# A change to a kernel

A Trainium2 kernel in raw Bass. Each change is traced through the code before it is run; then its result is given, and at the end why.

## The inputs

From the reference program:

~~~python
D_MODEL = 1024
BATCH = 1
SEQ = 512
DEPTH = 1
N_META = 16
SSM_WIDTH = D_MODEL // 2
SSM_GROUP = 16
SSM_GROUPS = SSM_WIDTH // SSM_GROUP
SSM_STATE = 64
MLSTM_WIDTH = D_MODEL // 2
MLSTM_HEADS = 4
MLSTM_HEAD_DIM = MLSTM_WIDTH // MLSTM_HEADS
MLSTM_CHUNK = 64
QK_CONV = 4
FFN_DIM = 2816
FFN_CONV = 3
NORM_EPS = 1e-6
PAD_LOG_INPUT_GATE = -1e4
IN_WIDTHS = (SSM_WIDTH, MLSTM_WIDTH, MLSTM_WIDTH, MLSTM_WIDTH, MLSTM_WIDTH, MLSTM_HEADS, MLSTM_HEADS, D_MODEL, D_MODEL)
IN_SPLITS = tuple(int(s) for s in np.cumsum(IN_WIDTHS)[:-1])
N_IN = int(sum(IN_WIDTHS))
HEAD_DIM = 64
N_HEADS = D_MODEL // HEAD_DIM
N_MOBA = N_HEADS // 4
N_FOX = (N_HEADS - N_MOBA) // 2
N_DIL = N_HEADS - N_MOBA - N_FOX
N_ALIBI = N_MOBA + N_DIL
MOBA_BLOCK = 256
MOBA_TOPK = 3
MOBA_QCHUNK = 32
FOX_QBLOCK = 128
DIL_PAIRS = ((128, 1), (512, 4), (2048, 16))
DIL_BLOCK = 128
D_FF = 4 * D_MODEL
QKV_COLS = 3 * D_MODEL
FOX_GATE_COLS = N_FOX * HEAD_DIM
W_MOBA = N_MOBA * HEAD_DIM
EPS = 1e-6
def setup_inputs(seed=0):
    out = dict(first_inputs(seed))
    for name, value in second_inputs(seed + 1).items():
        if name != "x":
            out[name + "_2"] = value
    return out
def setup_inputs(seed=0):
    import zlib
    import numpy as np
    out = dict(_drawn_inputs(seed))
    spreads = {}
    factors = {'g_mix_post': 3.292,
     'ssm_lambda_re': 8.0,
     'b_qk_conv': 4.444,
     'g_head_norm': 3.896,
     'g_ffn_pre': 3.214,
     'g_ffn_post': 4.757,
     'b_ffn_conv': 4.746,
     'attn_norm_2': 5.109,
     'b_forget_2': 3.489,
     'q_gain_2': 8.0,
     'k_gain_2': 8.0,
     'out_gain_2': 6.346,
     'mlp_norm_2': 4.356}
    for name, (base, spread) in spreads.items():
        noise = np.random.default_rng([zlib.crc32(name.encode()), seed]).standard_normal(out[name].shape)
        drawn = base * np.exp(spread * noise) if base else spread * noise
        out[name] = __import__('jax').numpy.asarray(drawn.astype(out[name].dtype))
    for name, factor in factors.items():
        out[name] = (out[name] * factor).astype(out[name].dtype)
    return out
~~~

## The kernel

This version passes the check below. Parts that the changes do not touch are left out, as marked.

~~~python
import math
from contextlib import contextmanager
import concourse.bass as bass
import numpy as np
from concourse import mybir
P = 128
D_MODEL = 1024
KT = D_MODEL // P
SEQ, META = 512, 16
T1 = SEQ + META
HALF = T1 // 2
SSM_W, SSM_GROUP, SSM_STATE = 512, 16, 64
PAIRS = SSM_W // SSM_GROUP // 2
CT = SSM_W // P
STEP = 4
CHUNKS = T1 // STEP
SEG = CHUNKS // 2
# ... lines 18 to 20 left out
N_MOBA, N_FOX = 4, 6
# ... lines 22 to 24 left out
RING = 4
PRE, POST = (0, 2, 4, 5), (1, 3)
GROUPS = ((0, 256), (256, 640), (640, 1024))
FOX_TILES = (2, 3, 4)
# ... lines 29 to 38 stand in the diff
U_MERGE = U_GLU + 2
U_OUT = U_MERGE + KT
# ... lines 41 to 74 left out
    def do(self, ins, sem=None):
        sem = sem or self.steps
        ins.then_inc(sem, 1)
        self.n[sem.name] = self.n.get(sem.name, 0) + 1
        self.last = (sem, self.value(sem))
    def fence(self):
        if self.last is not None:
            self.eng.wait_ge(*self.last)
    @contextmanager
    def loop(self, trips, per_trip):
        before = dict(self.n)
# ... lines 86 to 90 left out
        for sem, k in per_trip.items():
# ... lines 92 to 99 left out
def build(nc, w_units, x_t, cols_in, consts_in, sel_in, ssm_b_in, ssm_c_in, alibi_in, dil_in, out):
# ... lines 101 to 108 left out
        at = place[0]
        place[0] += size
        return at
    def at(name, shape, where, dt=fp32):
        return nc.alloc_sbuf_tensor_at(name, [P] + shape, dt, offset=where)
# ... lines 114 to 120 left out
    Z2 = region(tile528)
    sq = [fixed(f"sq{j}", [T1]) for j in range(2)]
    acc = fixed("acc", [T1])
    rs = fixed("rs", [T1])
    consts = fixed("consts", [5, P])
    ident, ones, blk64, mask_st, mask_qk = (consts[:, j, :] for j in range(5))
# ... lines 127 to 132 left out
    R = region(16 * T1 * 4 + 3 * 4 * T1 * 4)
    assert place[0] <= nc.sbuf_usable_end, (place[0], nc.sbuf_usable_end)
    x = at("x", [KT, T1], Zx)
    qk = at("qk", [2 * HEADS1, T1], Zx)
# ... lines 137 to 144 stand in the diff
    ysum = at("y_sum", [KT, T1], Z2)
    u = at("u", [CT, 4, CHUNKS], Zu)
    ya = at("y_a", [CT, T1], Zu)
    Wm = at("w_mlstm", [1360], Zu)
    num = at("num", [T1], Zu + 5440)
    b_pow = [at("b_pow0", [2, PAIRS * 32], Zv), at("b_pow1", [2, PAIRS * 32], Zv + 4096),
             at("b_pow2", [2, PAIRS * 32], Z2 + 12608), at("b_pow3", [2, PAIRS * 32], Z2 + 8512)]
    vs = at("v_tok", [5, 512], Zv)
    eye32 = at("eye32", [32], Zv + 8192)
# ... lines 154 to 164 stand in the diff
    yalo = at("ya_lo", [CT, T1], R + 24 * T1 * 4, f32r)
    fahi = at("ffn_hi", [KT, SEQ], R, f32r)
    falo = at("ffn_lo", [KT, SEQ], R + 16384, f32r)
    gp = [at(f"gate_pad{j}", [T1 + 2], R + 32768 + 2144 * j) for j in range(2)]
# ... lines 169 to 194 left out
    PS = nc.alloc_psum_tensor("ps", [P, 8, 512], fp32)
    sems = {}
    def sem(name):
        if name not in sems:
            sems[name] = nc.alloc_semaphore(name)
        return sems[name]
    raw_in = [sem(f"raw_in{j}") for j in range(RING)]
    hi_ready, lo_ready = sem("hi_ready"), sem("lo_ready")
    unit_done, evacuated = sem("unit_done"), sem("evacuated")
    act_steps, dve_steps, pool_steps = sem("act_steps"), sem("dve_steps"), sem("pool_steps")
    SLOTS = ("t", "f", "s", "c", "e1", "e2", "th", "k", "ca", "rho", "dt", "phi", "cm1", "sphi", "den", "em1", "cphi",
             "r", "nr", "ni", "r2", "p2r", "p2i", "ar", "r4", "zr", "zi", "p4r", "p4i")
    def sm(name):
        j = PAIRS * SLOTS.index("ni" if name == "ai" else name)
        return small[:, j:j + PAIRS]
# ... lines 210 to 214 left out
    def pair(slot):
        return PS[:, 2 * slot:2 * slot + 2, 0:HALF]
    def two(t):
        return t.rearrange("p (a b) -> p a b", a=2)
    def f32(t):
        return t.bitcast(fp32)
    S_OFF = [0, 528, 928, 1200, 1344]
    S_LEN = [T1 - P * j for j in range(5)]
    QB = [(0, 0), (2, 0), (0, 128), (1, 0)]
    block = nc.Block()
    with block as block:
        @block.sync
        def _(sp):
            sp.dma_start(cols[:, :], cols_in).then_inc(sem("cols_in"), 16)
            for n in range(RING):
                sp.dma_start(raw[:, n, :], w_units[n]).then_inc(raw_in[n], 16)
# ... lines 231 to 239 stand in the diff
                sp.dma_start(raw[:, j, :], w_units[bass.ds(r + s, 1), :, :].rearrange("a p c -> p (a c)")
                             if not isinstance(r, int) else w_units[r + s]).then_inc(raw_in[j], 16)
            trips = (UNITS - RING) // RING
            with sp.Fori(0, trips) as i:
# ... lines 244 to 247 left out
            for m in range(KT):
                sp.wait_ge(sem("out_ready"), m + 1)
                sp.dma_start(out[:, m * SEQ:(m + 1) * SEQ], ot[m % 2][:, :]).then_inc(sem(f"out_done{m % 2}"), 16)
            for j in range(2):
                sp.wait_ge(sem(f"out_done{j}"), 16 * KT // 2)
        @block.scalar
        def _(act):
# ... lines 255 to 281 left out
                act.wait_ge(sem("ms_ready"), norm + 1)
                A.do(dn.activation(acc[:, 0:n], rs[:, 0:n], ACT.Abs_reciprocal_sqrt), sem("rsqrt_ready"))
            for j, m0 in enumerate(X_PARTS[:-1]):
                m1 = X_PARTS[j + 1]
# ... lines 286 to 290 left out
                act.wait_ge(sem("lam_dve"), 1)
# ... lines 292 to 297 left out
            for m in range(KT):
                if m in X_PARTS:
                    act.wait_ge(sem(f"x_in{X_PARTS.index(m)}"), 16)
# ... lines 301 to 306 left out
            def gate_rows():
                act.wait_ge(evacuated, U_GATES + 1)
                A.do(dn.activation(acc[0:4, :], acc[0:4, :], ACT.Identity, bias=col("b_f", 0, 1, 0, 4)), sem("gate_z"))
                act.wait_ge(sem("gate_abs"), 1)
                A.do(dn.activation(sq[1][0:4, :], sq[1][0:4, :], ACT.Exp))
# ... lines 312 to 322 stand in the diff
                else:
                    act.wait_ge(sem("tap_added"), 3 * m)
                if m >= 2:
                    act.wait_ge(sem("qk_ready"), m - 1)
                src = qk[:, m, :]
# ... lines 328 to 333 left out
            def mlstm_weights(h):
# ... lines 335 to 339 left out
                A.do(dn.activation(two(sq[1][:, :]), PS[:, 6:8, 0:HALF], ACT.Exp, scale=-2.0), sem("bc_done"))
                act.wait_ge(sem("r2c_ready"), 1)
                if h == 0:
                    act.wait_ge(sem("ya_lo"), CT)
# ... lines 344 to 355 left out
            def mlstm_num(h):
# ... lines 357 to 359 left out
                A.do(dn.activation(two(acc[:, :]), PS[:, 6:8, 0:HALF], ACT.Square), sem("densq_ready"))
                A.do(dn.activation(two(num[:, :]), PS[:, 4:6, 0:HALF], ACT.Copy))
                A.do(dn.activation(two(sq[0][:, :]), PS[:, 4:6, 0:HALF], ACT.Square), sem("numsq_ready"))
            def mlstm_out(h):
                act.wait_ge(sem("z_ready"), h + 1)
                A.do(dn.activation(sq[1][:, :], acc[:, :], ACT.Abs_reciprocal_sqrt), sem("sd_ready"))
                act.wait_ge(sem("yb_pre"), h + 1)
                A.do(dn.activation(ybhi[:, h, :], num[:, :], ACT.Copy), sem("yb_hi"))
            for n in range(U_GLU):
                split_hi(n + LOOK)
                if n == 0:
                    rsqrt(0, T1)
# ... lines 372 to 393 stand in the diff
                        conv_taps(m)
                    if m:
                        act.wait_ge(sem("tap_added"), 3 * m)
                        A.do(dn.activation(qk[:, m - 1, :], cv[(m - 1) % 2][:, :], ACT.Silu), sem("qk_ready"))
                if n == GATE_AFTER:
                    act.wait_ge(sem("r2_mm"), 1)
# ... lines 400 to 429 stand in the diff
                    A.do(dn.activation(og[:, j, :], og[:, j, :], ACT.Sigmoid), sem("og_ready"))
                    act.wait_ge(sem("ya_ready"), 4)
                    act.wait_ge(sem("y_mm"), 4)
                    A.do(dn.activation(yahi[:, j, :], ya[:, j, :], ACT.Copy), sem("ya_hi"))
                if n >= U_GA - 1:
                    h, k = divmod(n - (U_GA - 1), 4)
                    if n >= U_GA:
                        act.wait_ge(evacuated, n + 1)
                        A.do(dn.activation(G[:, n - U_GA, :], G[:, n - U_GA, :], ACT.Sigmoid), sem("g_ready"))
# ... lines 439 to 443 left out
            for m in range(CT):
# ... lines 445 to 448 left out
                A.do(dn.activation(two(sq[m % 2][:, :]), view, ACT.Sigmoid), evacuated if m % 2 else sem("glu_sg"))
            for m in range(CT):
                act.wait_ge(sem("ya2_pre"), m + 1)
                A.do(dn.activation(yahi[:, m, :], ya[:, m, :], ACT.Copy), sem("ya2_hi"))
# ... lines 453 to 470 left out
            def ffn_hi(f, rf, fl, rfl):
                act.wait_ge(sem("fa_pre"), rf + (f + 1))
                dst = fahi[:, fl, :] if isinstance(rfl, int) else fahi[:, bass.ds(rfl + fl, 1), :].rearrange("p a b -> p (a b)")
# ... lines 474 to 673 left out
        def _(dve):
            Dv = Order(dve, dve_steps)
            v = nc.vector
            M, A_, S_ = ALU.mult, ALU.add, ALU.subtract
# ... lines 678 to 684 left out
            def tt(o, a, b, op, s=None):
                Dv.do(v.tensor_tensor(o, a, b, op), s)
# ... lines 687 to 698 left out
                ts(shape(rs), sums, 1.0 / D_MODEL, EPS, M, A_, sem("ms_ready"))
# ... lines 700 to 760 left out
            def discretise_3():
# ... lines 762 to 776 left out
                tt(sm("p4r"), sm("e1"), sm("e2"), S_, sem("lam_dve"))
            for m in range(KT):
                dve.wait_ge(sem("h1_hi"), m + 1)
                stt(hlo[:, m, :], x[:, m, :], col("g_mix_pre", m), f32(hhi[:, m, :]), M, S_, sem("h1_lo"))
# ... lines 781 to 785 left out
            Dv.do(v.tensor_reduce(eye32[:, :], ident.rearrange("p (g c) -> p c g", g=4), AX.X, A_))
            Dv.fence()
# ... lines 788 to 809 stand in the diff
                stt(sq[1][0:4, :], acc[0:4, :], -1.0, acc[0:4, :], M, ALU.min, sem("gate_abs"))
                ts(ii, ii, col("b_i", 0, 1, 0, 4), None, A_)
# ... lines 812 to 824 left out
                Dv.fence()
                tt(rows[0:4, :], acc[0:4, :], lf, S_)
# ... lines 827 to 842 stand in the diff
                        dve.wait_ge(sem("y_mm"), t - 1)
                Dv.fence()
                tt(m0, er, pr, M)
                tt(m1, ei, pi, M)
                tt(m2, ei, pr, M)
                tt(m3, er, pi, M, sem("e_used") if sg else None)
                Dv.fence()
                tt(m0, m0, m1, A_)
                tt(m2, m2, m3, S_)
                Dv.fence()
                for g in range(4):
                    decay = sm("r4")[:, 4 * t + g:4 * t + g + 1].to_broadcast([P, SEG])
# ... lines 855 to 870 stand in the diff
                sc = P ** -0.5
                stt(two(Wm[:, 0:T1]), PS[:, 6:8, 0:HALF], sc, two(Wm[:, 0:T1]), M, M)
# ... lines 873 to 876 left out
            def mlstm_den(h):
                dve.wait_ge(sem("densq_ready"), h + 1)
                Dv.fence()
                tt(acc[:, :], acc[:, :], sq[1][:, :], ALU.max, sem("den_used"))
                Dv.fence()
                ts(acc[:, :], acc[:, :], EPS, 1e-36, M, A_)
            def mlstm_out(h):
                dve.wait_ge(sem("ss_mm"), h + 1)
                Dv.fence()
                stt(two(acc[:, :]), PS[:, 4:6, 0:HALF], 1.0 / P, two(acc[:, :]), M, A_, sem("z_ready"))
# ... lines 887 to 893 left out
                stt(num[:, :], num[:, :], col("g_head", h), og[:, h, :], M, M, sem("yb_pre"))
# ... lines 895 to 913 stand in the diff
                    tt(two(qk[:, n - U_Q, :]), pair(s), two(rs[:, :]), M, evacuated)
                elif n < U_O:
# ... lines 916 to 918 left out
                    if j == 3:
                        dve.wait_ge(sem("vt_mm"), 1)
# ... lines 921 to 927 left out
                if n == 1:
# ... lines 929 to 931 left out
                    b_step(0)
                if 2 <= n <= STEP:
                    b_step(n - 1)
# ... lines 935 to 941 stand in the diff
                    tt(yalo[:, j, :], ya[:, j, :], f32(yahi[:, j, :]), S_, sem("ya_lo"))
                if n >= U_GA - 1:
                    h, k = divmod(n - (U_GA - 1), 4)
                    if h < HEADS1:
                        (lambda h: None, mlstm_probs, mlstm_den, mlstm_out)[k](h)
            for n in range(U_GLU, U_MERGE):
                split_lo(n + LOOK)
            for m in range(CT):
# ... lines 950 to 955 left out
                tt(ya[:, m, :], ya[:, m, :], sq[m % 2][:, :], M, sem("ya2_pre"))
            for m in range(CT):
                dve.wait_ge(sem("ya2_hi"), m + 1)
                tt(yalo[:, m, :], ya[:, m, :], f32(yahi[:, m, :]), S_, sem("ya2_lo"))
# ... lines 960 to 1303 left out
        def _(pool):
            Po = Order(pool, pool_steps)
            g = nc.gpsimd
            g_ts = g.tensor_scalar
            M, A_, S_ = ALU.mult, ALU.add, ALU.subtract
            def tt(o, a, b, op, s=None):
                Po.do(g.tensor_tensor(o, a, b, op), s)
            def post_norm(norm, n):
                for m in range(1, KT - 1):
# ... lines 1313 to 1331 stand in the diff
                tt(t4[2], pr[:, :, 0:k], bi, M)
# ... lines 1333 to 1353 stand in the diff
                    pool.wait_ge(sem("tap_ready"), 3 * m + k)
                    Po.fence()
                    tt(cv[m % 2][:, k:T1], cv[m % 2][:, k:T1], sq[k % 2][:, 0:T1 - k], A_, sem("tap_added"))
                if m == 4:
                    pool.wait_ge(sem("k_mm"), 1)
                    Po.do(g.memset(vs[:, 4, :], 0.0), sem("vz"))
            pool.wait_ge(sem("ya_lo"), CT)
            Po.do(g.memset(Wm[:, S_OFF[4]:S_OFF[4] + 16], 0.0))
            for h in range(HEADS1):
# ... lines 1363 to 1366 left out
                for j in range(5):
                    k = min(P, S_LEN[j])
                    tt(Wm[0:k, S_OFF[j]:S_OFF[j] + k], sq[0][0:k, P * j:P * j + k], mask_st[0:k, 0:k], A_, sem("diag_done"))
            post_norm(1, T1)
            s0, f = U_FFN, 0
            for tiles in FFN_CHUNKS:
                for q in range(tiles):
                    src, dst = gp[f % 2], cg[f % 2]
# ... lines 1375 to 1390 left out
            for i in range(KT):
                if i >= 2:
                    pool.wait_ge(sem("qk_mm"), 2 * (i - 1))
                for hh in range(2):
# ... lines 1395 to 1397 left out
                    else:
                        src = alibi_in[h:h + 1, :]
# ... lines 1400 to 1406 left out
        def _(pe):
            mm = nc.tensor.matmul
            def unit(s, r, xhi, xlo, outs, ready=None, base=0, blocks=None, last_of_unit=True, after=None):
                blocks = blocks or [(k, k) for k in range(KT)]
                for b, (kw, kx) in enumerate(blocks):
# ... lines 1412 to 1414 left out
                    for a, (wt, xt) in enumerate(((whi, xhi), (whi, xlo), (wlo, xhi))):
                        for o, c0, n in outs:
                            ins = mm(o, wt[:, s % RING, w], xt[:, kx, c0:c0 + n], start=(b == 0 and a == 0),
                                     stop=(b == len(blocks) - 1 and a == 2))
                    if last_of_unit and b == len(blocks) - 1:
                        ins.then_inc(unit_done, 1)
# ... lines 1421 to 1429 left out
            def column_sums(n, src, start, stop):
                outs = [(4, 0, HALF), (5, HALF, HALF)] if n == T1 else [(4, 0, SEQ)]
                for b, c0, k in outs:
                    ins = mm(PS[:, b, 0:k], ones, src[:, c0:c0 + k], start=start, stop=stop)
                return ins
            def post_stat(norm, n):
                pe.wait_ge(sem("sq_added"), 6 * (POST.index(norm) + 1))
                column_sums(n, acc, True, False)
                pe.wait_ge(sem("sq_ready"), KT * (POST.index(norm) + 1))
                column_sums(n, sq[1], False, True).then_inc(sem("stat_mm"), 1)
# ... lines 1440 to 1457 stand in the diff
                    ins = nc.tensor.transpose(PS[0:k, 4, 4 * j:4 * j + 4], sq[0][0:4, P * j:P * j + k], ident[0:4, 0:4])
                ins.then_inc(sem("r2_mm"), 1)
            def ssm_in(t):
                pe.wait_ge(sem("u_ready"), t + 1)
# ... lines 1462 to 1478 stand in the diff
                    for g in range(4):
                        q = slice(32 * g, 32 * g + 32)
                        c = slice(32 * (4 * t + g), 32 * (4 * t + g) + 32)
                        mm(PS[q, 4, P * t:P * t + 32], ident[:, q], dmat[:, t, :], start=True, stop=True,
                           tile_position=(0, 32 * g))
                        for ri in range(2):
                            ins = mm(PS[q, 4, P * t:P * t + P], b_pow[0][:, ri, c],
                                     c_pow[:, ri, 4 * t + g, 0:STEP, :].rearrange("p s c -> p (s c)"), start=False,
                                     stop=(ri == 1), skip_group_check=True, tile_position=(0, 32 * g))
                ins.then_inc(sem("k_mm"), 1)
            def ssm_out(t):
                pe.wait_ge(sem("x_ready"), t + 1)
# ... lines 1491 to 1518 stand in the diff
                for p0, b in ((0, 4), (32, 6)):
                    for k in range(2):
                        ins = mm(PS[:, b + k, 0:HALF], sel[p0:p0 + 4, h, :], rows[p0:p0 + 4, HALF * k:HALF * k + HALF],
                                 start=True, stop=True, tile_position=(p0, 0))
                ins.then_inc(sem("bc_mm"), 1)
            def mlstm_scores(h):
# ... lines 1525 to 1528 left out
                for j, (bank, c) in {1: (5, 0), 2: (4, 0), 3: (4, 272), 4: (4, 416)}.items():
                    k = min(P, S_LEN[j])
                    ins = mm(PS[0:k, bank, c:c + S_LEN[j]], qk[:, 4 + h, P * j:P * j + k], qk[:, h, P * j:T1],
                             start=True, stop=True)
                ins.then_inc(sem("s_mm"), 1)
            def mlstm_values(h):
                pe.wait_ge(sem("p_ready"), h + 1)
                for b, lhs in ((4, lambda j: vs[:, j, P * h:P * h + P]), (6, lambda j: ones)):
                    for k in range(2):
                        js = [j for j in range(5) if P * j < HALF * (k + 1)]
                        for j in js:
# ... lines 1540 to 1542 left out
                            ins = mm(PS[:, b + k, t0 - HALF * k:HALF], lhs(j), Wm[:, o:o + n], start=(j == 0),
                                     stop=(j == js[-1]), skip_group_check=True)
                ins.then_inc(sem("nd_mm"), 1)
            def mlstm_norm(h):
                pe.wait_ge(sem("numsq_ready"), h + 1)
                for k in range(2):
                    ins = mm(PS[:, 4 + k, 0:HALF], ones, sq[0][:, HALF * k:HALF * k + HALF], start=True, stop=True)
                ins.then_inc(sem("ss_mm"), 1)
            pe.wait_ge(sem("consts_in"), 16)
            for n in range(U_GLU):
                begin(n)
                if n == 0:
# ... lines 1555 to 1560 stand in the diff
                    gate_transposes()
                if n == K_AFTER:
                    ssm_kernel()
                if n in Y_AFTER:
# ... lines 1565 to 1572 stand in the diff
                        (mlstm_broadcast, mlstm_scores, mlstm_values, mlstm_norm)[k](h)
            pe.wait_ge(sem("z_ready"), HEADS1)
            pe.wait_ge(sem("den_used"), HEADS1)
            pe.wait_ge(sem("ya_lo"), CT)
# ... lines 1577 to 1589 left out
            pe.wait_ge(sem("ya2_lo"), CT)
# ... lines 1591 to 1801 left out
def kernel(x, meta_tokens, g_mix_pre, g_mix_post, w_in, b_gates, ssm_lambda_re, ssm_lambda_im, ssm_b_re, ssm_b_im,
# ... lines 1803 to 1812 left out
    c0 = SSM_W + 4 * 512
# ... lines 1814 to 1881 left out
    for h in range(N_MOBA):
        alibi[h] = slopes[n_dil + h] * np.arange(SEQ, dtype=np.float32)
    for h in range(n_dil):
        alibi[N_MOBA + N_FOX + h] = slopes[h] * np.arange(SEQ, dtype=np.float32)
    d = p + 3 * P - np.arange(SEQ)[None, :]
# ... lines 1887 to 1896 stand in the diff
    arrays = {"w_units": w_units, "x_t": x_t, "cols": cols, "consts": consts, "sel": sel.reshape(36, -1),
              "ssm_b": ssm_b, "ssm_c": ssm_c, "alibi": alibi, "dil": dil}
# ... lines 1899 to 1905 left out
~~~

## The check

Each version is built for the chip and then run in the instruction-level simulator with its race detector on. The run must end, and the outputs must be finite and agree with the reference within bounds. A version can fail by a data race, a semaphore race, a deadlock, NaN or inf, wrong values, a read of memory that it has not written, or a refusal by the build. The simulator fills memory that was never written with NaN and refuses most reads of bytes that still belong to an earlier tile. The race detector takes semaphore waits and drains, with what follows from them, as order. Queue order serves between TensorE's matmuls and transposes, except in the row-tile case below; on another engine it does not order a compute instruction's write after an earlier compute instruction's read, whatever the distance. It also counts as data races, when nothing orders them, two engines on one PSUM bank and 32-partition quadrant, reads included; two matmuls from different row tiles of one tiling mode into one bank and quadrant; and two Pool instructions in which different Q7 cores both read or both write the same 16 partitions, the cores being counted from each operand's start partition. A wait on an engine's compute instruction covers its earlier compute instructions. Most reads of SBUF or PSUM bytes last written under another tensor's name are refused, padding included.

## Change 1, to the kernel above

~~~diff
--- before.py
+++ after.py
@@ -29,10 +29,10 @@
 KA, KB = 5, 3
 OB_BANK = (2, 6)
 X_PARTS = (0, 1, 2, 4, 6, 8)
-B_AFTER, GATE_AFTER, K_AFTER = (5, 6), 7, 9
-E_AFTER, Y_AFTER = (8, 10, 12, 14), (11, 13, 15, 16)
+B_AFTER, GATE_AFTER, K_AFTER = (5, 6), 7, 10
+E_AFTER, Y_AFTER = (7, 10, 13, 16), (12, 15, 18, 19)
 BANK_DONE = (3, 2, 3, 4)
-VT_AFTER, VT_BANK = 15, (6, 6, 4, 6)
+VT_AFTER = (15, 18, 19, 23)
 CONV_LAG = 5
 U_U, U_GATES, U_Q, U_K, U_V, U_O, U_GA = 0, 4, 5, 9, 13, 17, 21
 U_GLU = U_GA + 16
@@ -137,8 +137,9 @@
     cv = [at(f"conv{j}", [T1], Z2 + 2112 * j) for j in range(2)]
     vT = [at(f"vT{j}", [T1], Z2 + 4288 + 2112 * j) for j in range(2)]
     vT += [acc, vT[0]]
-    b_t = [at(f"b_tmp{j}", [PAIRS * 32], Z2 + 2048 * j) for j in range(4)]
-    b_raw = at("b_raw", [2, PAIRS * 32], Z2 + 8512)
+    b_t = [at(f"b_tmp{j}", [PAIRS * 16], Z2 + 1024 * j) for j in range(4)]
+    b_c = [at(f"b_step{j}", [2, PAIRS * 16], Z2 + 4096 + 2048 * j) for j in range(2)]
+    kst = at("k_taps", [CT, P], Z2 + 6400)
     kblk = at("k_blk", [CT, 4, P], Z2 + 8512)
     ybhi = at("yb_hi", [HEADS1, T1], Z2, f32r)
     yblo = at("yb_lo", [HEADS1, T1], Z2 + 4 * T1 * 4, f32r)
@@ -154,11 +155,11 @@
     dmat = at("d_diag", [CT, 32], Zv + 8320)
     c_pow = at("c_pow", [2, PAIRS, STEP + 1, 32], R)
     bT = at("b_T", [2, CT, 4, P], R + 20480)
-    c_raw = at("c_raw", [2, PAIRS * 32], R + 20480)
     ph = at("phase", [2, PAIRS, SEG], R + 36864)
     rot = [at(f"rot{j}", [4, SEG], R + 45312 + 1056 * j) for j in range(4)]
     xst = [at(f"x_state{j}", [2, 4, CHUNKS + 1], R + 49536 + 4256 * j) for j in range(2)]
-    c_t = [at(f"c_tmp{j}", [PAIRS * 32], R + 49536 + 2048 * j) for j in range(4)]
+    c_t = [at(f"c_tmp{j}", [PAIRS * 16], R + 49536 + 1024 * j) for j in range(4)]
+    c_c = [at(f"c_step{j}", [2, PAIRS * 16], R + 49536 + 4096 + 2048 * j) for j in range(2)]
     G = at("gates", [2 * KT, T1], R)
     og = at("o_gate", [HEADS1, T1], R + 16 * T1 * 4)
     yahi = at("ya_hi", [CT, T1], R + 20 * T1 * 4, f32r)
@@ -231,9 +232,9 @@
                 if n == 0:
                     sp.dma_start(consts[:, :, :], consts_in.rearrange("p (a b) -> p a b", a=5)).then_inc(sem("consts_in"), 16)
                 if n == 1:
-                    sp.dma_start(b_raw[:, :, :], ssm_b_in.rearrange("p (a b) -> p a b", a=2)).then_inc(sem("ssm_b_in"), 16)
+                    sp.dma_start(b_c[1][:, :, :], ssm_b_in.rearrange("p (a b) -> p a b", a=2)).then_inc(sem("ssm_b_in"), 16)
                 if n == 2:
-                    sp.dma_start(c_raw[:, :, :], ssm_c_in.rearrange("p (a b) -> p a b", a=2)).then_inc(sem("ssm_c_in"), 16)
+                    sp.dma_start(c_c[0][:, :, :], ssm_c_in.rearrange("p (a b) -> p a b", a=2)).then_inc(sem("ssm_c_in"), 16)
             sp.dma_start(sel[0:36, :, :], sel_in.rearrange("p (a b) -> p a b", a=4)).then_inc(sem("sel_in"), 16)
             def load(s, r, j):
                 sp.wait_ge(lo_ready, r + (s - RING + 1))
@@ -312,11 +313,23 @@
                 A.fence()
                 A.do(dn.activation(sq[1][0:4, :], sq[1][0:4, :], ACT.Ln, bias=1.0), sem("gate_ln"))
             def chunk_tokens(t):
-                act.wait_ge(evacuated, t + 1)
-                for g in range(4):
-                    for s in range(STEP):
-                        A.do(dn.activation(u[32 * s:32 * s + 32, t, g, :], sq[t % 2][32 * g:32 * g + 32, s:T1:STEP], ACT.Copy),
-                             sem("u_ready") if g == 3 and s == STEP - 1 else None)
+                act.wait_ge(sem("u_turned"), t + 1)
+                A.do(dn.activation(u[:, t, :, :], PS[:, 4:8, 0:CHUNKS], ACT.Copy), sem("u_ready"))
+            def b_expand(j):
+                act.wait_ge(sem("b_step"), j + 1)
+                if j == 0:
+                    act.wait_ge(sem("zeros"), 5)
+                for hf in range(2):
+                    p, c = slice(64 * hf, 64 * hf + 64), slice(16 * hf, 16 * hf + 16)
+                    A.do(dn.activation(b_pow[j][p, :, :].rearrange("p k (a b) -> p k a b", b=32)[:, :, :, c],
+                                       b_c[j % 2][p, :, :].rearrange("p k (a b) -> p k a b", b=16), ACT.Copy),
+                         sem("b_ready") if hf else None)
+            def c_expand(j):
+                act.wait_ge(sem("c_step"), j + 1)
+                for hf in range(2):
+                    p, c = slice(64 * hf, 64 * hf + 64), slice(16 * hf, 16 * hf + 16)
+                    A.do(dn.activation(c_pow[p, :, :, j, c], c_c[j % 2][p, :, :].rearrange("p k (a b) -> p k a b", b=16),
+                                       ACT.Copy), sem("c_ready") if hf else None)
             def conv_taps(m):
                 if m == 0:
                     act.wait_ge(sem("r2_mm"), 1)
@@ -372,22 +385,23 @@
                     step_sizes()
                 if n == 1:
                     phase_functions()
-                if n < U_GATES:
-                    chunk_tokens(n)
+                if 1 <= n <= CT:
+                    chunk_tokens(n - 1)
+                if n == 2:
+                    c_expand(0)
                 if n == U_GATES:
                     gate_rows()
+                if 2 <= n <= 5:
+                    b_expand(n - 2)
                 if n in B_AFTER:
                     ri = B_AFTER.index(n)
-                    for s in range(STEP):
-                        act.wait_ge(sem("bt_mm"), ri * STEP + s + 1)
-                        if ri == 0 and s == 0:
-                            act.wait_ge(sem("lam_dve"), 2)
-                            act.wait_ge(sem("ssm_tables"), 1)
-                        q = slice(32 * (STEP - 1 - s), 32 * (STEP - s))
-                        for g in range(4):
-                            A.do(dn.activation(bT[q, ri, :, g, :],
-                                               PS[32 * g:32 * g + 32, 4 + s, :].rearrange("p (a b) -> p a b", a=CT),
-                                               ACT.Copy), sem("bt_copied") if g == 3 else None)
+                    for t in range(CT):
+                        act.wait_ge(sem("bt_mm"), ri * CT + t + 1)
+                        A.do(dn.activation(bT[:, ri, t, :, :], PS[:, 4 + t, :].rearrange("p (a b) -> p a b", a=4), ACT.Copy),
+                             sem("bt_copied"))
+                if n in B_AFTER:
+                    c_expand(1 + 2 * B_AFTER.index(n))
+                    c_expand(2 + 2 * B_AFTER.index(n))
                 if 0 <= n - U_Q - CONV_LAG <= 2 * HEADS1:
                     m = n - U_Q - CONV_LAG
                     if m < 2 * HEADS1:
@@ -400,30 +414,27 @@
                     A.do(dn.activation(r2c[:, 0:16], PS[:, 4, 0:16], ACT.Copy))
                     A.do(dn.activation(r2c[0:16, 16:20], PS[0:16, 4, 16:20], ACT.Copy), sem("r2c_ready"))
                 if n == K_AFTER:
+                    act.wait_ge(sem("k_mm"), 1)
+                    A.do(dn.activation(kst[:, :, :], PS[:, 4, :].rearrange("p (a b) -> p a b", a=CT), ACT.Copy), sem("k_out"))
                     act.wait_ge(sem("kz"), 1)
-                    act.wait_ge(sem("k_mm"), 1)
+                    A.fence()
                     for s in range(STEP):
                         for g in range(4):
                             k = 32 * (STEP - s)
-                            A.do(dn.activation(kblk[32 * s:32 * s + 32, :, g, 32 * s:P],
-                                               PS[32 * g:32 * g + 32, 4, :].rearrange("p (a b) -> p a b", a=CT)[:, :, 0:k],
+                            A.do(dn.activation(kblk[32 * s:32 * s + 32, :, g, 32 * s:P], kst[32 * g:32 * g + 32, :, 0:k],
                                                ACT.Copy), sem("k_ready") if g == 3 else None)
                 if n in Y_AFTER:
                     t = Y_AFTER.index(n)
                     act.wait_ge(sem("y_mm"), t + 1)
-                    for g in range(4):
-                        for s in range(STEP):
-                            c0 = CHUNKS * (g % 2)
-                            A.do(dn.activation(ya[32 * g:32 * g + 32, t, s:T1:STEP],
-                                               PS[32 * s:32 * s + 32, 4 + g // 2, c0:c0 + CHUNKS], ACT.Gelu_apprx_tanh),
-                                 sem("ya_ready") if g == 3 and s == STEP - 1 else None)
-                if VT_AFTER <= n < VT_AFTER + 4:
-                    j = n - VT_AFTER
-                    b = VT_BANK[j]
+                    A.do(dn.activation(ya[:, t, :].rearrange("p (c a b) -> p a b c", a=2, b=2),
+                                       PS[:, 4:6, 0:2 * CHUNKS].rearrange("p a (b c) -> p a b c", b=2), ACT.Gelu_apprx_tanh),
+                         sem("ya_ready"))
+                if n in VT_AFTER:
+                    j = VT_AFTER.index(n)
                     act.wait_ge(sem("vt_mm"), j + 1)
                     act.wait_ge(sem("vz"), 1)
-                    A.do(dn.activation(vs[:, 0:4, P * j:P * j + P], PS[:, b, :].rearrange("p (a b) -> p a b", a=4), ACT.Copy))
-                    A.do(dn.activation(vs[0:16, 4, P * j:P * j + P], PS[0:16, b + 1, 0:P], ACT.Copy), sem("vs_ready"))
+                    A.do(dn.activation(vs[:, 0:4, P * j:P * j + P], PS[:, 6, :].rearrange("p (a b) -> p a b", a=4), ACT.Copy))
+                    A.do(dn.activation(vs[0:16, 4, P * j:P * j + P], PS[0:16, 7, 0:P], ACT.Copy), sem("vs_ready"))
                 if U_O <= n < U_GA:
                     j = n - U_O
                     act.wait_ge(evacuated, n + 1)
@@ -788,22 +799,24 @@
             for t in range(CT):
                 ts(dmat[:, t, :], eye32[:, :], col("ssm_d", t), 0.0, M, A_, sem("d_ready"))
             def wide(name):
-                return sm(name).unsqueeze(2).to_broadcast([P, PAIRS, 32])
+                return sm(name).unsqueeze(2).to_broadcast([P, PAIRS, 16])
             def b_step(j):
                 if j == 0:
                     dve.wait_ge(sem("ssm_b_in"), 16)
-                src = b_raw if j == 0 else b_pow[j - 1]
+                if j >= 2:
+                    dve.wait_ge(sem("b_ready"), j - 1)
+                src, dst = b_c[(j + 1) % 2], b_c[j % 2]
                 cr, ci = (wide("zr"), wide("zi")) if j == 0 else (wide("ar"), wide("ai"))
-                sr, si = (src[:, k, :].rearrange("p (a b) -> p a b", b=32) for k in range(2))
-                t3 = [t[:, :].rearrange("p (a b) -> p a b", b=32) for t in b_t]
+                sr, si = (src[:, k, :].rearrange("p (a b) -> p a b", b=16) for k in range(2))
+                t3 = [t[:, :].rearrange("p (a b) -> p a b", b=16) for t in b_t]
                 Dv.fence()
                 tt(t3[0], sr, cr, M)
                 tt(t3[1], si, ci, M)
                 tt(t3[2], sr, ci, M)
                 tt(t3[3], si, cr, M)
                 Dv.fence()
-                tt(b_pow[j][:, 0, :], b_t[0][:, :], b_t[1][:, :], S_)
-                tt(b_pow[j][:, 1, :], b_t[2][:, :], b_t[3][:, :], A_, sem("b_ready"))
+                tt(dst[:, 0, :], b_t[0][:, :], b_t[1][:, :], S_)
+                tt(dst[:, 1, :], b_t[2][:, :], b_t[3][:, :], A_, sem("b_step"))
             def gate_rows():
                 lf, ii = sq[1][0:4, :], sq[0][0:4, :]
                 dve.wait_ge(sem("gate_z"), 1)
@@ -827,16 +840,29 @@
                 Dv.do(v.tensor_copy(rows[32:36, :], lf), sem("rows_ready"))
             ones_row = ones[0:4, 0:1].to_broadcast([4, T1])
             zero_row = ident[0:4, 64:65].to_broadcast([4, T1])
-            def rotate(t, sg):
+            def rotate(t, sg, back):
                 m0, m1, m2, m3 = (t_[:, :, :] for t_ in rot)
                 pr, pi = (ph[:, k, 4 * t:4 * t + 4, :] for k in range(2))
                 X = xst[t % 2]
                 c0 = sg * SEG
                 er, ei = (PS[:, 4:8, CHUNKS * k + c0:CHUNKS * k + c0 + SEG] for k in range(2))
+                if back:
+                    Dv.fence()
+                    tt(m1, m0, pr, M)
+                    tt(m3, m2, pi, M)
+                    Dv.fence()
+                    tt(X[:, 0, :, 1 + c0:1 + c0 + SEG], m1, m3, S_)
+                    Dv.fence()
+                    tt(m1, m0, pi, M)
+                    tt(m3, m2, pr, M)
+                    Dv.fence()
+                    tt(X[:, 1, :, 1 + c0:1 + c0 + SEG], m1, m3, A_, sem("x_ready") if sg else None)
+                    return
                 if sg == 0:
                     dve.wait_ge(sem("e_mm"), t + 1)
                     if t == 0:
-                        dve.wait_ge(sem("ssm_tables"), 2)
+                        dve.wait_ge(sem("phases"), 1)
+                        dve.wait_ge(sem("c_ready"), STEP + 1)
                         for j in range(2):
                             Dv.do(v.memset(xst[j][:, :, :, 0:1], 0.0))
                     if t >= 2:
@@ -855,16 +881,6 @@
                     for k, w in ((0, rot[0]), (1, rot[2])):
                         start = X[:, k, g, SEG:SEG + 1] if sg else 0.0
                         Dv.do(v.tensor_tensor_scan(w[:, g, :], decay, w[:, g, :], start, M, A_))
-                Dv.fence()
-                tt(m1, m0, pr, M)
-                tt(m3, m2, pi, M)
-                Dv.fence()
-                tt(X[:, 0, :, 1 + c0:1 + c0 + SEG], m1, m3, S_)
-                Dv.fence()
-                tt(m1, m0, pi, M)
-                tt(m3, m2, pr, M)
-                Dv.fence()
-                tt(X[:, 1, :, 1 + c0:1 + c0 + SEG], m1, m3, A_, sem("x_ready") if sg else None)
             def mlstm_probs(h):
                 dve.wait_ge(sem("w_ready"), h + 1)
                 dve.wait_ge(sem("s_mm"), h + 1)
@@ -895,19 +911,23 @@
                 dve.wait_ge(sem("yb_hi"), h + 1)
                 tt(yblo[:, h, :], num[:, :], f32(ybhi[:, h, :]), S_, sem("yb_lo"))
             for n in range(U_GLU):
-                if n - 1 in E_AFTER:
-                    rotate(E_AFTER.index(n - 1), 1)
                 split_lo(n + LOOK)
                 if n == 0:
                     rstd(0, T1)
+                if n - 1 in E_AFTER:
+                    rotate(E_AFTER.index(n - 1), 0, True)
+                if n - 2 in E_AFTER:
+                    rotate(E_AFTER.index(n - 2), 1, True)
                 dve.wait_ge(unit_done, n + 1)
                 s = n % 2
                 if n < U_GATES:
                     if n >= 2:
-                        dve.wait_ge(sem("u_ready"), n - 1)
-                    tt(two(sq[n % 2][:, :]), pair(s), two(rs[:, :]), M, evacuated)
+                        dve.wait_ge(sem("u_turned"), n - 1)
+                    tt(sq[n % 2][:, :].rearrange("p (s b c) -> p b c s", s=STEP, b=2),
+                       pair(s).rearrange("p b (c s) -> p b c s", s=STEP),
+                       two(rs[:, :]).rearrange("p b (c s) -> p b c s", s=STEP), M, evacuated)
                 elif n == U_GATES:
-                    dve.wait_ge(sem("u_ready"), CT)
+                    dve.wait_ge(sem("u_turned"), CT)
                     tt(two(sq[0][0:4, :]), PS[0:4, 2 * s:2 * s + 2, 0:HALF], two(rs[0:4, :]), M)
                     tt(two(acc[0:4, :]), PS[32:36, 2 * s:2 * s + 2, 0:HALF], two(rs[32:36, :]), M, evacuated)
                 elif n < U_V:
@@ -935,7 +955,9 @@
                 if n == U_GATES:
                     gate_rows()
                 if n in E_AFTER:
-                    rotate(E_AFTER.index(n), 0)
+                    rotate(E_AFTER.index(n), 0, False)
+                if n - 1 in E_AFTER:
+                    rotate(E_AFTER.index(n - 1), 1, False)
                 if U_O <= n < U_GA:
                     j = n - U_O
                     dve.wait_ge(sem("ya_hi"), j + 1)
@@ -1313,19 +1335,21 @@
                     pool.wait_ge(sem("sq_ready"), KT * POST.index(norm) + m + 1)
                     Po.fence()
                     tt(acc[:, 0:n], acc[:, 0:n], sq[m % 2][:, 0:n], A_, sem("sq_added"))
+            for j in (0, 2, 3, 1):
+                Po.do(g.memset(b_pow[j][:, :, :], 0.0), sem("zeros"))
+            Po.do(g.memset(c_pow[:, :, :, :, :], 0.0), sem("zeros"))
             pool.wait_ge(sem("ssm_c_in"), 16)
-            cre, cim = (c_raw[:, k, :].rearrange("p (a b) -> p a b", b=32) for k in range(2))
-            Po.do(g.tensor_scalar(c_pow[:, 0, :, 0, :], cre, 1.0, None, M))
-            Po.do(g.tensor_scalar(c_pow[:, 1, :, 0, :], cim, -1.0, None, M), sem("ssm_tables"))
+            Po.do(g.tensor_scalar(c_c[0][:, 1, :], c_c[0][:, 1, :], -1.0, None, M), sem("c_step"))
             pool.wait_ge(sem("lam_dve"), 2)
             pr, pi = ph[:, 0, :, :], ph[:, 1, :, :]
+            p_t = [at(f"phase_tmp{j}", [PAIRS * SEG // 2], R + 20480 + 2112 * j) for j in range(4)]
             Po.do(g.tensor_copy(pr[:, :, 0:1], sm("p4r").unsqueeze(2)))
             Po.do(g.tensor_copy(pi[:, :, 0:1], sm("p4i").unsqueeze(2)))
             m = 1
             while m < SEG:
                 k = min(m, SEG - m)
                 br, bi = (q[:, :, m - 1:m].to_broadcast([P, PAIRS, k]) for q in (pr, pi))
-                t4 = [t[:, 0:PAIRS * k].rearrange("p (a b) -> p a b", a=PAIRS) for t in c_t]
+                t4 = [t[:, 0:PAIRS * k].rearrange("p (a b) -> p a b", a=PAIRS) for t in p_t]
                 Po.fence()
                 tt(t4[0], pr[:, :, 0:k], br, M)
                 tt(t4[1], pi[:, :, 0:k], bi, M)
@@ -1333,21 +1357,24 @@
                 tt(t4[3], pi[:, :, 0:k], br, M)
                 Po.fence()
                 tt(pr[:, :, m:m + k], t4[0], t4[1], S_)
-                tt(pi[:, :, m:m + k], t4[2], t4[3], A_)
+                tt(pi[:, :, m:m + k], t4[2], t4[3], A_, sem("phases") if m + k == SEG else None)
                 m += k
-            wr, wi = (sm(k).unsqueeze(2).to_broadcast([P, PAIRS, 32]) for k in ("ar", "ai"))
+            wr, wi = (sm(k).unsqueeze(2).to_broadcast([P, PAIRS, 16]) for k in ("ar", "ai"))
             for j in range(STEP):
-                cr, cn = (c_pow[:, k, :, j, :] for k in range(2))
-                t3 = [t[:, :].rearrange("p (a b) -> p a b", b=32) for t in c_t]
+                cr, cn = (c_c[j % 2][:, k, :].rearrange("p (a b) -> p a b", b=16) for k in range(2))
+                t3 = [t[:, :].rearrange("p (a b) -> p a b", b=16) for t in c_t]
+                if j:
+                    pool.wait_ge(sem("c_ready"), j)
                 Po.fence()
                 tt(t3[0], cr, wr, M)
                 tt(t3[1], cn, wi, M)
                 tt(t3[2], cn, wr, M)
                 tt(t3[3], cr, wi, M)
                 Po.fence()
-                tt(c_pow[:, 0, :, j + 1, :], t3[0], t3[1], A_)
-                tt(c_pow[:, 1, :, j + 1, :], t3[2], t3[3], S_, sem("ssm_tables") if j == STEP - 1 else None)
-            pool.wait_ge(sem("bt_mm"), 2 * STEP)
+                dr, dn_ = (c_c[(j + 1) % 2][:, k, :].rearrange("p (a b) -> p a b", b=16) for k in range(2))
+                tt(dr, t3[0], t3[1], A_)
+                tt(dn_, t3[2], t3[3], S_, sem("c_step"))
+            pool.wait_ge(sem("bt_mm"), 2 * CT)
             Po.do(g.memset(kblk[:, :, :, :], 0.0), sem("kz"))
             for m in range(2 * HEADS1):
                 for k in range(1, 4):
@@ -1440,18 +1467,34 @@
             def tile_sum(norm, n, m):
                 pe.wait_ge(sem("tile_sq"), KT * PRE.index(norm) + m + 1)
                 column_sums(n, sqm[m] if norm == 5 else sq[m % 2], m == 0, m == KT - 1).then_inc(sem("tile_summed" if m < KT - 1 else "stat_mm"), 1)
+            def turn_tokens(t):
+                pe.wait_ge(evacuated, t + 1)
+                if t == 0:
+                    pe.wait_ge(sem("ms_ready"), 1)
+                else:
+                    pe.wait_ge(sem("u_ready"), t)
+                for s in range(STEP):
+                    for g in range(4):
+                        q = slice(32 * g, 32 * g + 32)
+                        ins = mm(PS[32 * s:32 * s + 32, 4 + g, 0:CHUNKS], ident[q, q], sq[t % 2][q, CHUNKS * s:CHUNKS * s + CHUNKS],
+                                 start=True, stop=True, tile_position=(32 * g, 32 * s))
+                ins.then_inc(sem("u_turned"), 1)
             def b_transposes(ri):
                 pe.wait_ge(sem("b_ready"), STEP)
                 if ri == 0:
-                    pe.wait_ge(sem("ms_ready"), 1)
-                for s in range(STEP):
+                    pe.wait_ge(sem("u_ready"), CT)
+                for t in range(CT):
                     if ri:
-                        pe.wait_ge(sem("bt_copied"), s + 1)
-                    for t in range(CT):
-                        ins = nc.tensor.transpose(PS[:, 4 + s, P * t:P * t + P], b_pow[s][:, ri, P * t:P * t + P], ident)
+                        pe.wait_ge(sem("bt_copied"), t + 1)
+                    for g in range(4):
+                        c = 32 * (4 * t + g)
+                        for s in range(STEP):
+                            q = 32 * (STEP - 1 - s)
+                            ins = mm(PS[q:q + 32, 4 + t, P * g:P * g + P], b_pow[s][:, ri, c:c + 32], ident, start=True, stop=True,
+                                     tile_position=(0, q))
                     ins.then_inc(sem("bt_mm"), 1)
             def gate_transposes():
-                pe.wait_ge(sem("bt_copied"), 2 * STEP)
+                pe.wait_ge(sem("bt_copied"), 2 * CT)
                 pe.wait_ge(sem("rows_ready"), 1)
                 for j in range(5):
                     k = min(P, T1 - P * j)
@@ -1462,17 +1505,19 @@
                 if t == 0:
                     pe.wait_ge(sem("r2c_ready"), 1)
                 else:
-                    pe.wait_ge(sem("k_ready"), STEP)
+                    pe.wait_ge(sem("k_out"), 1)
                     pe.wait_ge(sem("e_used"), t)
                 if t >= 2:
                     pe.wait_ge(sem("ya_ready"), t - 1)
+                if t == CT - 1:
+                    pe.wait_ge(sem("vs_ready"), 1)
                 for g in range(4):
                     for ri in range(2):
                         ins = mm(PS[:, 4 + g, CHUNKS * ri:CHUNKS * ri + CHUNKS], bT[:, ri, t, g, :], u[:, t, g, :],
                                  start=True, stop=True)
                 ins.then_inc(sem("e_mm"), 1)
             def ssm_kernel():
-                pe.wait_ge(sem("ssm_tables"), 2)
+                pe.wait_ge(sem("c_ready"), STEP)
                 pe.wait_ge(sem("d_ready"), CT)
                 pe.wait_ge(sem("e_used"), 1)
                 for t in range(CT):
@@ -1491,28 +1536,36 @@
                 pe.wait_ge(sem("e_used"), min(t + 2, CT))
                 if t == CT - 1:
                     pe.wait_ge(sem("ya_ready"), t)
+                pe.wait_ge(sem("k_ready"), STEP)
+                pe.wait_ge(sem("c_ready"), STEP + 1)
                 X = xst[t % 2]
-                for g in range(4):
-                    y = PS[:, 4 + g // 2, CHUNKS * (g % 2):CHUNKS * (g % 2) + CHUNKS]
-                    mm(y, kblk[:, t, g, :], u[:, t, g, :], start=True, stop=False)
-                    for ri in range(2):
-                        ins = mm(y, c_pow[:, ri, 4 * t + g, 1:STEP + 1, :].rearrange("p s c -> p (s c)"), X[:, ri, g, 0:CHUNKS], start=False, stop=(ri == 1))
+                for s in range(STEP):
+                    c0 = CHUNKS * (s % 2)
+                    for term in range(3):
+                        for g in range(4):
+                            q = slice(32 * g, 32 * g + 32)
+                            if term == 0:
+                                lhs, rhs = kblk[:, t, g, 32 * s:32 * s + 32], u[:, t, g, :]
+                            else:
+                                lhs, rhs = c_pow[:, term - 1, 4 * t + g, s + 1, :], X[:, term - 1, g, 0:CHUNKS]
+                            ins = mm(PS[q, 4 + s // 2, c0:c0 + CHUNKS], lhs, rhs, start=(term == 0), stop=(term == 2),
+                                     skip_group_check=True, tile_position=(0, 32 * g))
                 ins.then_inc(sem("y_mm"), 1)
             def v_transposes(j):
-                b = VT_BANK[j]
                 pe.wait_ge(evacuated, U_V + j + 1)
-                if j in (0, 1):
-                    pe.wait_ge(sem("e_used"), CT)
-                if j in (1, 3):
-                    pe.wait_ge(sem("vs_ready"), j if j == 1 else 2)
-                if j == 2:
-                    pe.wait_ge(sem("ya_ready"), CT)
+                pe.wait_ge(sem("e_used"), CT - 1 if j == 0 else CT)
+                if j:
+                    pe.wait_ge(sem("vs_ready"), j)
+                if j == CT - 1:
+                    pe.wait_ge(sem("densq_ready"), 1)
                 for k in range(4):
-                    nc.tensor.transpose(PS[:, b, P * k:P * k + P], vT[j][:, P * k:P * k + P], ident)
-                nc.tensor.transpose(PS[0:16, b + 1, 0:P], vT[j][:, 512:T1], ident).then_inc(sem("vt_mm"), 1)
+                    nc.tensor.transpose(PS[:, 6, P * k:P * k + P], vT[j][:, P * k:P * k + P], ident)
+                nc.tensor.transpose(PS[0:16, 7, 0:P], vT[j][:, 512:T1], ident).then_inc(sem("vt_mm"), 1)
             def mlstm_broadcast(h):
                 pe.wait_ge(sem("sel_in"), 16)
-                pe.wait_ge(sem("vs_ready"), 4)
+                pe.wait_ge(sem("vs_ready"), CT if h else CT - 1)
+                if h == 0:
+                    pe.wait_ge(sem("ya_ready"), CT)
                 if h:
                     pe.wait_ge(sem("z_ready"), h)
                     pe.wait_ge(sem("den_used"), h)
@@ -1555,6 +1608,8 @@
                     unit(n, 0, hhi, hlo, halves(n), sem("h1_lo"), after=lambda b: tile_sum(0, T1, b))
                 else:
                     unit(n, 0, hhi, hlo, halves(n))
+                if 1 <= n <= CT:
+                    turn_tokens(n - 1)
                 if n in B_AFTER:
                     b_transposes(B_AFTER.index(n))
                 if n == GATE_AFTER:
@@ -1565,8 +1620,8 @@
                     ssm_out(Y_AFTER.index(n))
                 if n in E_AFTER:
                     ssm_in(E_AFTER.index(n))
-                if VT_AFTER <= n < VT_AFTER + 4:
-                    v_transposes(n - VT_AFTER)
+                if n in VT_AFTER:
+                    v_transposes(VT_AFTER.index(n))
                 if n >= U_GA - 1:
                     h, k = divmod(n - (U_GA - 1), 4)
                     if h < HEADS1:
@@ -1887,10 +1942,10 @@
     count = (d >= 0) * ((d <= 128) * 1 + ((d % 4 == 0) & (d <= 512)) + ((d % 16 == 0) & (d <= 2048)))
     dil = np.concatenate([np.where(count > 0, 0.0, NEG), count], 1).astype(np.float32)
     def diagonal(re, im):
-        t = np.zeros((2, SSM_STATE, 2, PAIRS, 2, SSM_GROUP), np.float32)
+        t = np.zeros((2, SSM_STATE, 2, PAIRS, SSM_GROUP), np.float32)
         for k, a in enumerate((re, im)):
             for g in range(2):
-                t[g, :, k, :, g, :] = a.reshape(PAIRS, 2, SSM_STATE, SSM_GROUP)[:, g].transpose(1, 0, 2)
+                t[g, :, k] = a.reshape(PAIRS, 2, SSM_STATE, SSM_GROUP)[:, g].transpose(1, 0, 2)
         return t.reshape(P, -1)
     ssm_b = diagonal(np.asarray(ssm_b_re)[0], np.asarray(ssm_b_im)[0])
     ssm_c = diagonal(*(np.ascontiguousarray(np.asarray(a)[0].transpose(0, 2, 1)) for a in (ssm_c_re, ssm_c_im)))
~~~

### Trace

1. Hunks, in order.
 - Constants: K_AFTER 10, E_AFTER (7,10,13,16), Y_AFTER (12,15,18,19), VT_AFTER (15,18,19,23).
 - Z2: `b_t` shrinks, new `b_c` and `kst`. R: `c_raw` goes, `c_t` shrinks, new `c_c`.
 - SP: loads `b_c[1]` and `c_c[0]`.
 - ACT: `chunk_tokens` is one copy from banks 4-7; `b_expand`, `c_expand`; bT copies per t; k through `kst`; one Gelu; V from banks 6,7.
 - DVE: narrow `b_step`; `rotate` split by `back`; chunk-ordered evacuation into `sq`.
 - Pool: five zero memsets (`zeros`), negation in `c_c[0]`, phases through new `p_t`, steps in `c_c`.
 - PE: `turn_tokens`, tiled `b_transposes`, tiled `ssm_out`, changed waits.
 - Host: `diagonal` packs 16 columns.

2. Z2 layout. `b_t` covers 0..4096, `b_c` 4096..8192, `kst` 6400..8448, `b_pow3` 8512..12608, `b_pow2` 12608..16704. `kst` overlaps vT[1] (6400..8512). DVE writes vT[1] at n=14 behind `unit_done` 15. PE passed `pe.wait_ge(sem("k_ready"), STEP)` at n=12, so ACT's reads of `kst` are finished. This closes. `b_c[1]` under `kst` is last read by `b_expand(3)`; PE waits `b_ready` 4 before `b_transposes`, and ACT waits `bt_mm`, then `k_mm`.

3. Does the token path keep its meaning? DVE's output `(s b c)` puts token 4(66b+c)+s at column 132s+66b+c. PE takes columns 132s..132s+132 of rows 32g and writes rows 32s of bank 4+g. ACT copies to u[:, t, g, :], the old layout. Row tile g writes only bank 4+g, so no two row tiles meet in one bank.

4. Its semaphores. `turn_tokens(0)` at n=1 waits `evacuated` 1 and `ms_ready` 1. `turn_tokens(1)` waits `u_ready` 1, ACT's copy at n=1. The last, t=3 at n=4, waits `evacuated` 4. DVE at n=2 waits `u_turned` 1 before rewriting sq[0]; at n=4 it waits `u_turned` 4. Neither side waits for something behind itself.

5. `b_step`. j=0 reads b_c[1] and writes b_c[0]; `b_expand(0)` reads b_c[0]. j=2 writes b_c[0] after `b_ready` 1; j=3 writes b_c[1] after `b_ready` 2. ACT waits `zeros` 5 before writing into `b_pow`. The zero halves and the buffers are covered.

6. `c_c` values. Pool's step j writes c_c[(j+1)%2], which held value j-1 for `c_expand(j-1)`; `pool.wait_ge(sem("c_ready"), j)` covers that read. First: step 0 has no wait and writes the unused c_c[1]. Last: step 3 waits `c_ready` 3, writes c_c[0], and makes `c_step` 5. `xst` (R+49536..58048) overlies `c_t` and `c_c`; DVE's memset at n=7 waits `c_ready` 5, which follows `c_step` 5 and so Pool's last reads. Good.

7. `p_t`. `R + 20480 + 2112 * j`, each 16*66/2*4 = 2112 bytes, so R+20480..28928. The largest k is 32, 512 elements of 528: it fits. `bT` is at R+20480, 16384 bytes; its ri=0 half is 8192 bytes, R+20480..28672. Almost all of `p_t` lies under bT[:, 0]. Question: what keeps ACT's first bT copy behind Pool's phase loop?

8. Pool's side: `pool.wait_ge(sem("lam_dve"), 2)`, two `tensor_copy`, then seven rounds (m=1,2,4,8,16,32,64) of four multiplies into `t4` and two combining reads. The last increments `phases`. Only then come `c_c` steps and `c_step` 2. Nothing in that loop waits for ACT or PE.

9. ACT's side at n=5, ri=0, t=0: `act.wait_ge(sem("bt_mm"), ri * CT + t + 1)`, then the Copy to bT[:, 0, 0]. The diff removed `act.wait_ge(sem("lam_dve"), 2)` and `act.wait_ge(sem("ssm_tables"), 1)` here. The c_expand calls at n=5, waiting `c_step` 2 and 3, stand after the four copies. Until then ACT has from Pool `c_step` 1 and `zeros` 5, both issued before the phase loop.

10. Could the order come transitively? `bt_mm` 1 follows PE's waits on `b_ready` 4 and `u_ready` 4. `b_ready` follows `b_step`, whose printed waits are `ssm_b_in` and `b_ready`; `u_ready` follows `u_turned` and `evacuated`. `lam_dve` 2 orders Pool's loop after DVE, the opposite direction. The first printed wait for `phases` is `dve.wait_ge(sem("phases"), 1)` at n=7, and ACT's first wait for `c_step` 2 is after the copies. Unprinted lines are unchanged, and `phases`, `zeros` and `c_step` are new names, so they cannot supply this edge by them; Pool's stream up to the loop is printed after its helpers. The Trainium skill ("Trainium Architecture — The Big Picture") says engines run in parallel and synchronise only through semaphores. ACT's write and Pool's `p_t` reads and writes are therefore unordered: a data race, even if Pool happens to finish sooner.

11. `ssm_out`. For each s, term 0 starts each quadrant g, terms 1 and 2 add. s=1 starts in bank 4 after s=0 is complete, so clearing the bits does no harm, as the Trainium skill's PSUM page describes for `first_mm`. The Gelu view maps s=2a+b to bank 4+a, column 132b+c, token 4c+2a+b. Values agree.

12. Later schedule. At n=9 DVE finishes X for t=0; ssm_out(0) at n=12 needs `x_ready` 1 and `e_used` 2, the latter from n=11. `ssm_in(3)` at n=16 needs `vs_ready` 1 from ACT at n=15. `v_transposes(3)` at n=23 needs `densq_ready` 1, from values issued at n=22; ACT's dispatch of `mlstm_num` is left out. No printed cycle appears.

13. Weighing. Space, layout, token turn and SSM accumulation hold. The one fault found, met first, is bT[:, 0] against `p_t` at n=5, with no wait covering Pool's phase loop. Real overlap in time could also spoil the phases, but the missing order exists on every schedule. The forecast is a data race.

Verdict before the run: it fails with a data race (chance of passing: 6 in 100).

### Result

The version failed with a data race.

~~~text
RaceCondition: Single-core race (core 0)
WRITE(b_T_92) without proper synchronization with prior op READ(phase_tmp0_4807) which is Pool instruction #18, but this WRITE is only synchronized with Pool instructions through #11.
Prior Instruction I-4819 :  PL TensorTensor wait:S[pool_steps]>=6 out=[dt.float32@phase_93_set+1:[[2112, 128], [66, 16]]] in=[dt.float32@phase_tmp0_4807_set:[[528, 128], [1, 16]], dt.float32@phase_tmp1_4808_set:[[528, 128], [1, 16]]] op=AluOpType.subtract  update:S[pool_steps]++1
Current Instruction I-337 : ACT Activation wait:S[bt_mm]>=1 out=[dt.float32@b_T_92_set:[[4096, 128], [1, 512]]] in=[dt.float32@ps_set+2048:[[4096, 128], [1, 512]], 0, 1, 0] func=ActivationFunctionType.Copy  update:S[bt_copied]++1
~~~

## Trying a fix

Step 10 found this race: ACT's I-337 writes `bT` (`b_T_92`) while Pool's I-4819, instruction #18, reads `p_t`; ACT is ordered only through #11. A wait for `phases` covers the loop. Recounting also shows ACT awaiting `ya_ready` 4 at n=17 before supplying it at n=19.

~~~diff
--- before.py
+++ after.py
@@ -396,4 +396,6 @@
                 if n in B_AFTER:
                     ri = B_AFTER.index(n)
+                    if ri == 0:
+                        act.wait_ge(sem("phases"), 1)
                     for t in range(CT):
                         act.wait_ge(sem("bt_mm"), ri * CT + t + 1)
@@ -440,7 +442,9 @@
                     act.wait_ge(evacuated, n + 1)
                     A.do(dn.activation(og[:, j, :], og[:, j, :], ACT.Sigmoid), sem("og_ready"))
+                if n == U_GA - 1:
                     act.wait_ge(sem("ya_ready"), 4)
                     act.wait_ge(sem("y_mm"), 4)
-                    A.do(dn.activation(yahi[:, j, :], ya[:, j, :], ACT.Copy), sem("ya_hi"))
+                    for j in range(CT):
+                        A.do(dn.activation(yahi[:, j, :], ya[:, j, :], ACT.Copy), sem("ya_hi"))
                 if n >= U_GA - 1:
                     h, k = divmod(n - (U_GA - 1), 4)
@@ -959,8 +963,8 @@
                 if n - 1 in E_AFTER:
                     rotate(E_AFTER.index(n - 1), 1, False)
-                if U_O <= n < U_GA:
-                    j = n - U_O
-                    dve.wait_ge(sem("ya_hi"), j + 1)
-                    tt(yalo[:, j, :], ya[:, j, :], f32(yahi[:, j, :]), S_, sem("ya_lo"))
+                if n == U_GA - 1:
+                    for j in range(CT):
+                        dve.wait_ge(sem("ya_hi"), j + 1)
+                        tt(yalo[:, j, :], ya[:, j, :], f32(yahi[:, j, :]), S_, sem("ya_lo"))
                 if n >= U_GA - 1:
                     h, k = divmod(n - (U_GA - 1), 4)
~~~

`phases` follows Pool's last `p_t` reads and needs nothing from ACT's copies, so it covers both halves of `bT` without a cycle. All four `yahi` and `yalo` steps move to n=20, after the last Gelu at n=19 and before `mlstm_weights(0)` waits for `ya_lo`; their counts stay four. Left-out waits in DVE's gate evacuation, or in other early uses of the reused regions, remain the main risk, but a pass is more likely than not. Chance of passing: 66 in 100.

The patched version passed the check.

The pass confirms the three hunks together. Neither half was run alone, so the hang at n=17 was never seen, and no chip ran the patched version. The patch cures the race, but ACT's first `bT` copies can no longer overlap Pool's phase loop. Placing `p_t` under `rot` and `c_t` could keep that overlap, but only with its four tiles cut to the 512 elements that the loop uses: at 528 elements they take 8448 bytes of the 8320 there and would reach into `c_c[0]`. By the printed code the `yahi` copies could also stand at n=19, after the fourth Gelu.

## Why change 1 failed

Scratch laid under a later tensor that another engine writes needs an order, by one wait or a chain of waits, from the scratch's last accesses to that tensor's first writes on the same bytes. The code and the message give this rule, and the Trainium skill agrees that engines are ordered only through semaphores. Before the change the phase temporaries were `c_t` at R+49536. What lay under `bT` was `c_raw`, and `ssm_tables` 1 covered its reads.

The second rule is that an engine must not wait for its own later increment. It comes from the code alone, since no run reached it. The old last Y slot, 16, kept `ya_ready` 4 ahead of the waits that begin at n=17.

A chip would be exposed to the race too: a late phase loop would lose temporaries or overwrite `bT` (not run).

The trace in hindsight. The forecast of a data race was right. Steps 7 to 10 decided it: the overlap, Pool's loop, and the lack of any later Pool step that ACT had waited for. The result settles step 10's doubt about a transitive order.

Step 12 is false where it says "No printed cycle appears." ACT raises `ya_ready` at n=12, 15, 18 and 19, so at n=17 only two of the four increments have been made and ACT waits on itself (not run; the race was reported first). Step 13's "The one fault found" leaves this out. The patched version lacks the hang: the `yahi` copies and DVE's `yalo` work stand at n=20.

Step 12 left ACT's dispatch of `mlstm_num` open, since those lines are left out; the patched version ran to its end with them unchanged.

To carry over. When scratch is moved under a later tensor and waits at that tensor's first write are removed, list the last access of every occupant and find the wait that covers it. When a schedule constant moves an increment later, check that no unchanged wait for it on the same engine now comes before it, either directly or through another engine.
